# A change to a kernel

A Trainium2 kernel in Tile. Each change is traced through the code before it is run; then its result is given, and at the end why.

## The inputs

From the reference program:

~~~python
D_MODEL = 1024
BATCH = 1
SEQ = 512
DEPTH = 1
HEAD_DIM = 64
N_DIFF_HEADS = D_MODEL // 256
DIFF_WIDTH = N_DIFF_HEADS * 2 * HEAD_DIM
N_NAT_HEADS = D_MODEL // 128
NAT_WIDTH = N_NAT_HEADS * HEAD_DIM
MIX_WIDTH = DIFF_WIDTH + NAT_WIDTH
GRID_W = 64
NAT_KH_MAX = 8
NAT_KW = 16
Q_BLOCK = 128
N_EXPERTS = 32
TOP_K = 4
D_FF_EXPERT = D_MODEL
SWIGLU_LIMIT = 7.0
SWIGLU_ALPHA = 1.702
MOE_BLOCK = 128
RMS_EPS = 1e-6
kernel_name = "hybrid_diffattn_natten_moe_encoder"
_drawn_inputs = setup_inputs
def setup_inputs(seed: int = 0) -> dict:
    key = jax.random.key(seed)
    ks = jax.random.split(key, 24)
    f32 = jnp.float32
    D, F = D_MODEL, D_FF_EXPERT
    n = lambda k, shape, s: jax.random.normal(k, shape, f32) * s
    return {
        "x": n(ks[0], (BATCH, SEQ, D), 1.0),
        "c": n(ks[1], (BATCH, D), 1.0),
        "w_ada": n(ks[2], (DEPTH, D, 6 * D), 0.5 * D ** -0.5),
        "b_ada": n(ks[3], (DEPTH, 6 * D), 0.02),
        "g_pre_mix": 1.0 + n(ks[4], (DEPTH, D), 0.02),
        "g_post_mix": 1.0 + n(ks[5], (DEPTH, D), 0.02),
        "w_in": n(ks[6], (DEPTH, D, 3 * MIX_WIDTH), D ** -0.5),
        "w_out": n(ks[7], (DEPTH, MIX_WIDTH, D), MIX_WIDTH ** -0.5),
        "lam_q1": n(ks[8], (DEPTH, HEAD_DIM), 0.1),
        "lam_k1": n(ks[9], (DEPTH, HEAD_DIM), 0.1),
        "lam_q2": n(ks[10], (DEPTH, HEAD_DIM), 0.1),
        "lam_k2": n(ks[11], (DEPTH, HEAD_DIM), 0.1),
        "g_subln": 1.0 + n(ks[12], (DEPTH, 2 * HEAD_DIM), 0.02),
        "nat_rpb": n(ks[13], (DEPTH, N_NAT_HEADS, 2 * NAT_KH_MAX - 1, 2 * NAT_KW - 1), 0.02),
        "g_pre_ffn": 1.0 + n(ks[14], (DEPTH, D), 0.02),
        "g_post_ffn": 1.0 + n(ks[15], (DEPTH, D), 0.02),
        "w_router": n(ks[16], (DEPTH, D, N_EXPERTS), D ** -0.5),
        "b_router": n(ks[17], (DEPTH, N_EXPERTS), 0.01),
        "w1": n(ks[18], (DEPTH, N_EXPERTS, D, 2 * F), D ** -0.5),
        "b1": n(ks[19], (DEPTH, N_EXPERTS, 2 * F), 0.01),
        "w2": n(ks[20], (DEPTH, N_EXPERTS, F, D), F ** -0.5),
        "b2": n(ks[21], (DEPTH, N_EXPERTS, D), 0.01),
    }
def setup_inputs(seed=0):
    import zlib
    import numpy as np
    out = dict(_drawn_inputs(seed))
    spreads = {}
    factors = {'g_pre_mix': 4.667,
     'g_post_mix': 4.234,
     'lam_k1': 6.26,
     'lam_q2': 6.278,
     'g_subln': 3.871,
     'nat_rpb': 8.0,
     'g_post_ffn': 8.0,
     'b_router': 3.171,
     'b1': 8.0,
     'b2': 8.0}
    for name, (base, spread) in spreads.items():
        noise = np.random.default_rng([zlib.crc32(name.encode()), seed]).standard_normal(out[name].shape)
        drawn = base * np.exp(spread * noise) if base else spread * noise
        out[name] = __import__('jax').numpy.asarray(drawn.astype(out[name].dtype))
    for name, factor in factors.items():
        out[name] = (out[name] * factor).astype(out[name].dtype)
    return out
~~~

## The kernel

This version passes the check below. Parts that the changes do not touch are left out, as marked.

~~~python
from contextlib import ExitStack
import concourse.bass as bass
import concourse.tile as tile
from concourse import mybir
from concourse._compat import with_exitstack
from concourse.masks import make_identity
F32 = mybir.dt.float32
F32R = mybir.dt.float32r
BF16 = mybir.dt.bfloat16
I32 = mybir.dt.int32
U32 = mybir.dt.uint32
AF = mybir.ActivationFunctionType
ALU = mybir.AluOpType
AX = mybir.AxisListType
PSUM = bass.MemoryType.PSUM
DRAM = bass.MemoryType.DRAM
P = 128
D = 1024
L = 512
KT = D // P
NT = L // P
NE = 32
TOPK = 4
EPS = 1e-6
NEG = -1.0e30
LAM_INIT = 0.2
MAXOVER = 16
RING_A = 4
RING_B = 4
NDYN = 2
@with_exitstack
def encoder_layer(ctx: ExitStack, tc: tile.TileContext, x, c, w_ada, b_ada, g_pre_mix, g_post_mix,
# ... lines 33 to 35 left out
    ENG = mybir.EngineType
    xr = x[0].rearrange("(r i c) d -> i r c d", r=8, i=4)
    outr = out[0].rearrange("(r i c) d -> i r c d", r=8, i=4)
    cp = ctx.enter_context(tc.tile_pool(name="cp", bufs=1))
    rawa = ctx.enter_context(tc.tile_pool(name="rawa", bufs=RING_A))
    drp = ctx.enter_context(tc.tile_pool(name="drp", bufs=1, space=DRAM))
    def split(hi, lo, src):
        nc.scalar.activation(hi, src, AF.Copy)
        nc.vector.tensor_tensor(out=lo, in0=src, in1=hi.bitcast(F32), op=ALU.subtract)
    def rsqrt(v, y, h, q):
        nc.vector.tensor_scalar(y.bitcast(I32), v.bitcast(I32), -0.5, 1597463007.0, ALU.mult, ALU.add)
        nc.vector.tensor_scalar(h, v, -0.5, None, ALU.mult)
        yield 1
        for i in range(3):
            nc.vector.tensor_mul(q, y, y)
            nc.vector.tensor_mul(q, q, h)
            nc.vector.scalar_tensor_tensor(out=v if i == 2 else y, in0=q, scalar=1.5, in1=y, op0=ALU.add, op1=ALU.mult)
            yield 1
    def rstd(pool, ss):
        n = ss.shape[-1]
        nc.vector.tensor_scalar(ss, ss, 1.0 / D, EPS, ALU.mult, ALU.add)
        w = pool.tile([P, 3, n], F32, name="rq")
        for _ in rsqrt(ss, w[:, 0, :], w[:, 1, :], w[:, 2, :]):
            pass
# ... lines 60 to 62 left out
    class Feed:
        def __init__(self):
            self.items, self.ready, self.n = [], [], 0
        def add(self, name, *srcs, ring=0):
            self.items.append((name, srcs, ring))
        def load(self):
# ... lines 69 to 72 left out
            w = rings[ring].tile([P, 2048], F32, tag="raw%d" % ring, name="raw")
# ... lines 74 to 87 left out
        def take(self, name):
            got, w = self.ready.pop(0)
            assert got == name, (got, name)
            return w
    feed = Feed()
    def add_ada(n):
        for h in range(2):
            feed.add("ada%d" % n, adaw[:, h * 4:h * 4 + 4, n * 512:(n + 1) * 512])
    def add_in(kind, g):
        col = (1536 if g >= 2 else 0) + (g % 2) * 256 + {"q": 0, "k": 512, "v": 1024}[kind]
        feed.add("%s%d" % (kind, g), winv[:, :, col:col + 256])
# ... lines 99 to 111 left out
    ident = cp.tile([P, P], F32, name="ident")
    make_identity(nc, ident)
    mod_d = drp.tile([4, 4 * D], F32, name="mod_d")
    x1 = cp.tile([P, NT, D], F32, name="x1")
    mixT = x1.rearrange("p t (k q) -> p k t q", k=KT)
    with ExitStack() as m:
        k1 = m.enter_context(tc.tile_pool(name="k1", bufs=1))
        k2 = m.enter_context(tc.tile_pool(name="k2", bufs=2))
        k3 = m.enter_context(tc.tile_pool(name="k3", bufs=3))
        pp = m.enter_context(tc.tile_pool(name="pp", bufs=2, space=PSUM))
        m.enter_context(tc.manual_schedule(engines={ENG.PE, ENG.SP}))
        st = m.enter_context(tc.tile_pool(name="st", bufs=1))
        rows = st.tile([4 * KT, P], F32, name="rows")
        for t in range(NT):
            nc.sync.dma_start(x1[:, t, :], xr[t])
            if t == 0:
                for n, src in enumerate((c[0], b_ada[0, D:2 * D], b_ada[0, 0:D], g_pre_mix[0])):
# ... lines 129 to 131 left out
        hTh = k1.tile([P, KT, L], F32R, name="hTh")
        hTl = k1.tile([P, KT, L], F32R, name="hTl")
        cz = k1.tile([P, KT, 32], F32, name="cz")
        def ada_chunk(n, tag):
            ps = pp.tile([P, 512], F32, tag=tag, name="adaps")
            for hk in range(2):
                wv = feed.take("ada%d" % n).rearrange("p (k n) -> p k n", k=4)
                for k in range(4):
                    nc.tensor.matmul(ps[k * 32:k * 32 + 32, :], cz[:, hk * 4 + k, :], wv[:, k, :],
                                     start=(hk == 0), stop=(hk == 1), skip_group_check=True)
                feed.load()
            part = k2.tile([P, 512], F32, name="part", bufs=1)
            nc.scalar.activation(part, ps, AF.Copy)
            return part
        if True:
            cps = pp.tile([P, 4, KT], F32, tag="O", name="cps")
            nc.tensor.transpose(cps.rearrange("p a k -> p (a k)"), rows, ident[:4 * KT, :4 * KT])
            cols = st.tile([P, 4, KT], F32, name="cols")
            nc.vector.tensor_copy(cols, cps)
            sg = st.tile([P, KT], F32, name="sg")
# ... lines 152 to 155 left out
            ss = st.tile([P, 2, NT], F32, name="ss")
            rs = st.tile([P, NT], F32, name="rs")
            for i in range(NT):
                for j in range(2):
                    jk = k2.tile([P, L], F32, tag="s0", name="jk", bufs=3)
# ... lines 161 to 163 left out
            def xturn(i):
                xt = x1[:, i, :]
                nc.vector.tensor_scalar_mul(xt, xt, rs[:, i:i + 1])
                for q in range(2):
                    tp = pp.tile([P, 4, P], F32, tag="T", name="tp")
                    for j in range(4):
                        k = 4 * q + j
                        nc.tensor.transpose(tp[:, j, :], xt[:, k * P:(k + 1) * P], ident)
                    nc.scalar.activation(xnT[:, 4 * q:4 * q + 4, i, :], tp, AF.Copy)
            ones = st.tile([P, 1], F32, name="ones")
            nc.gpsimd.memset(ones, 1.0)
            gs = st.tile([P, KT], F32, name="gs")
            sh = st.tile([P, KT], F32, name="sh")
            def modcol(n, hs, dst):
                part = ada_chunk(n, "mm")
                mcol = pp.tile([P, 4], F32, tag="O", name="mcol")
                for j in range(4):
                    nc.tensor.matmul(mcol[:, j:j + 1], part[:, j * P:(j + 1) * P], ones, start=True, stop=True)
                nc.vector.tensor_tensor(out=dst[:, hs], in0=mcol, in1=cols[:, 1 if dst is gs else 2, hs], op=ALU.add)
                if dst is gs:
                    nc.vector.scalar_tensor_tensor(out=gs[:, hs], in0=gs[:, hs], scalar=1.0, in1=cols[:, 3, hs],
                                                   op0=ALU.add, op1=ALU.mult)
            for hf in range(2):
                hs = slice(hf * 4, hf * 4 + 4)
                modcol(2 + hf, hs, gs)
                if hf == 0:
# ... lines 190 to 199 left out
        pi = k1.tile([P, 1], I32, name="pi")
        ci = k1.tile([P, 1], I32, name="ci")
        pf = k1.tile([P, 1], F32, name="pf")
        cf = k1.tile([P, 1], F32, name="cf")
        nc.gpsimd.iota(pi, pattern=[[0, 1]], base=0, channel_multiplier=1)
        nc.vector.tensor_scalar(ci, pi, 15, None, ALU.bitwise_and)
        nc.vector.tensor_copy(pf, pi)
        nc.vector.tensor_copy(cf, ci)
        posq = k1.tile([P, 1], F32, name="posq")
        nc.vector.tensor_scalar_mul(pf, pf, 4.0)
        nc.vector.scalar_tensor_tensor(out=posq, in0=cf, scalar=-3.0, in1=pf, op0=ALU.mult, op1=ALU.add)
        dist = k1.tile([P, 7 * P], F32, name="dist")
        nc.gpsimd.iota(dist.rearrange("p (a r c) -> p a r c", a=7, r=8), pattern=[[-16, 7], [-64, 8], [-1, 16]], base=48,
                       channel_multiplier=0, allow_small_or_imprecise_dtypes=True)
        nc.vector.tensor_scalar(dist, dist, posq, None, ALU.add)
        nc.vector.scalar_tensor_tensor(out=dist, in0=dist, scalar=-1.0, in1=dist, op0=ALU.mult, op1=ALU.max)
        mask = k1.tile([P, 7 * P], F32, name="mask")
        mlo = k1.tile([P, 3], F32, name="mlo")
        nc.vector.tensor_scalar(mlo[:, 0:1], cf, 8.0, None, ALU.add)
        nc.vector.tensor_scalar(mlo[:, 1:2], cf, -8.0, 0.0, ALU.add, ALU.max)
        nc.vector.tensor_scalar(mlo[:, 2:3], cf, 8.0, 8.0, ALU.min, ALU.add)
        wnd = k2.tile([P, 7 * P], F32, tag="tab", name="wnd", bufs=3)
        MOFF = (0, 3 * P, 5 * P)
        for n, nb in ((0, 3), (1, 2), (2, 2)):
            sl = slice(MOFF[n], MOFF[n] + nb * P)
            nc.gpsimd.iota(wnd[:, sl].rearrange("p (a r c) -> p a r c", a=nb, r=8), pattern=[[16, nb], [0, 8], [1, 16]],
                           base=0, channel_multiplier=0, allow_small_or_imprecise_dtypes=True)
            nc.vector.tensor_scalar(wnd[:, sl], wnd[:, sl], mlo[:, n:n + 1], None, ALU.subtract)
            nc.vector.tensor_scalar(mask[:, sl], wnd[:, sl], 0.0, NEG, ALU.is_lt, ALU.mult)
            nc.vector.tensor_scalar(wnd[:, sl], wnd[:, sl], 16.0, NEG, ALU.is_ge, ALU.mult)
            nc.vector.tensor_add(mask[:, sl], mask[:, sl], wnd[:, sl])
        lv = k2.tile([P, 4, 64], F32, tag="s0", name="lv", bufs=3)
        for n, a in enumerate((lam_q1, lam_k1, lam_q2, lam_k2)):
            nc.gpsimd.dma_start(lv[:, n, :], bass.AP(a.tensor, a.offset, [[0, P], [1, 64]]))
        le = k1.tile([P, 2], F32, name="le")
        lj = k1.tile([P, 64], F32, name="lj")
# ... lines 236 to 238 left out
        en = k1.tile([P, 2], F32, name="en")
        ei = k1.tile([P, 2], I32, name="ei")
        er = k1.tile([P, 2], F32, name="er")
        nc.vector.tensor_scalar(en, le, 1.4426950408889634, 127.0, ALU.mult, ALU.min)
        nc.vector.tensor_scalar(ei, en, -126.0, None, ALU.max)
        nc.vector.tensor_copy(en, ei)
        nc.vector.scalar_tensor_tensor(out=er, in0=en, scalar=-0.693359375, in1=le, op0=ALU.mult, op1=ALU.add)
        nc.vector.scalar_tensor_tensor(out=er, in0=en, scalar=2.12194440e-4, in1=er, op0=ALU.mult, op1=ALU.add)
        nc.vector.tensor_scalar(er, er, -1.0, 1.0, ALU.max, ALU.min)
        nc.vector.tensor_scalar_mul(le, er, 1.0 / 40320)
        for cf_ in (1.0 / 5040, 1.0 / 720, 1.0 / 120, 1.0 / 24, 1.0 / 6, 0.5, 1.0):
# ... lines 250 to 253 left out
        lam2 = k1.tile([P, 2], F32, name="lam2")
# ... lines 255 to 257 left out
        onesr = k1.tile([P, P], F32R, name="onesr")
        nc.gpsimd.memset(onesr.bitcast(F32), 1.0 / P)
        gsub = k1.tile([P, 1], F32, name="gsub")
        nc.gpsimd.dma_start(gsub, g_subln[0].rearrange("(p o) -> p o", o=1))
        nc.vector.tensor_scalar_mul(gsub, gsub, 1.0 - LAM_INIT)
        RW = 1536
        rpb_d = drp.tile([8, 16, 64], F32, name="rpb_d")
        rpb_q = drp.tile([8, P * RW], F32, name="rpb_q")
        rz = k1.tile([P, 64], F32, name="rz")
        def rpb_rows():
            nc.gpsimd.memset(rz, 0.0)
            for h in range(8):
                nc.gpsimd.dma_start(rz[h * 16:h * 16 + 15, 16:47], nat_rpb[0, h])
            nc.gpsimd.dma_start(rpb_d.rearrange("h r u -> (h r) u"), rz)
        def rpb_skew(h):
            nc.sync.dma_start(bass.AP(rpb_q.tensor, rpb_q.offset + h * P * RW, [[16 * RW + 64, 8], [RW + 1, 16], [1, 1024]]),
                                bass.AP(rpb_d.tensor, rpb_d.offset + h * 1024, [[0, 8], [0, 16], [1, 1024]]))
        def win(name):
            w = feed.take(name)
            wh = k2.tile([P, KT, 256], F32R, tag="wh", name="wh")
            wl = k2.tile([P, KT, 256], F32R, tag="wl", name="wl")
            wv = w.rearrange("p (k n) -> p k n", k=KT)
            for hs in (slice(0, 4), slice(4, 8)):
                split(wh[:, hs, :], wl[:, hs, :], wv[:, hs, :])
            feed.load()
            return wh, wl
        def three(ps, ah, al, bh, bl, k, n):
            nc.tensor.matmul(ps, ah, bh, start=(k == 0), stop=False)
            nc.tensor.matmul(ps, al, bh, start=False, stop=False)
            nc.tensor.matmul(ps, ah, bl, start=False, stop=(k == n - 1))
        vals, qks = {}, {}
        def subln(h):
            def tmp(tag, bufs):
                return k2.tile([P, NT, P], F32, tag=tag, name="sub", bufs=bufs)
# ... lines 292 to 294 left out
            sqh = k2.tile([P, NT, P], F32R, tag="sqh", name="sqh", bufs=1)
            sql = k2.tile([P, NT, P], F32R, tag="sql", name="sql", bufs=1)
# ... lines 297 to 299 left out
            ps = pp.tile([P, NT, P], F32, tag="T", name="ps")
            nc.tensor.matmul(ps, onesr, sqh, start=True, stop=False)
            nc.tensor.matmul(ps, onesr, sql, start=False, stop=True)
            nc.vector.tensor_scalar(v, ps, EPS, None, ALU.add)
            y, hh, q = tmp("sy", 1), tmp("sqh", 1), tmp("sql", 1)
# ... lines 305 to 309 left out
        def stream():
            def half(ps, w, mt, kk):
                cs = slice(mt * P, (mt + 1) * P)
                for k in range(4 * kk, 4 * kk + 4):
                    three(ps, w[0][:, k, cs], w[1][:, k, cs], hTh[:, k, :], hTl[:, k, :], k, KT)
            def ada(n):
                part = ada_chunk(n, "mm")
                nc.gpsimd.dma_start(mod_d[:, (n - 4) * 512:(n - 3) * 512],
                                    part.rearrange("(q r) n -> q r n", q=4)[:, 0, :])
            wv = win("v0")
            wq = win("q0")
            for g in range(4):
                vh = k2.tile([P, NT, 256], F32R, name="vh")
                vl = k2.tile([P, NT, 256], F32R, name="vl")
                for t in range(NT):
                    ps = pp.tile([P, 512], F32, tag="mm", name="ps")
                    ts = slice(t * P, (t + 1) * P)
                    for k in range(KT):
                        three(ps[:, :256], hTh[:, k, ts], hTl[:, k, ts], wv[0][:, k, :], wv[1][:, k, :], k, KT)
                    split(vh[:, t, :], vl[:, t, :], ps[:, :256])
                    yield False
                vals[g] = (vh, vl)
                wk = win("k%d" % g)
                for mt in range(2):
                    qk = []
                    for n, w in enumerate((wq, wk)):
                        ps = pp.tile([P, 512], F32, tag="mm", name="ps")
                        half(ps, w, mt, 0)
                        yield False
                        half(ps, w, mt, 1)
                        qh = k2.tile([P, L], F32R, tag="qh%d" % n, name="qh")
                        ql = k2.tile([P, L], F32R, tag="ql%d" % n, name="ql")
# ... lines 342 to 353 left out
                        if n == 0:
                            yield False
                    qks[2 * g + mt] = qk
                    yield True
                    ada(4 + 2 * g + mt)
                    yield False
        def softmax_num(S, T, ncol, mx, sums, tag):
            s = k2.tile([P, L], F32, tag=tag, name="s", bufs=3)
            s = s[:, :ncol]
            nc.vector.tensor_tensor_reduce(out=s, in0=S, in1=T, scale=-1.0, scalar=3.0e38, op0=ALU.add, op1=ALU.min,
                                           accum_out=mx)
            nc.scalar.activation(s, s, AF.Exp, bias=mx, scale=-1.0, accum_out=sums)
            return s
        def scores(qk, r, qt, ks):
            qh, ql, kh, kl = qk
            S = pp.tile([P, 512], F32, tag="S", name="S")
            n = ks.stop - ks.start
            q = slice(qt * P, (qt + 1) * P)
            three(S[:, :n], qh[r, q], ql[r, q], kh[r, ks], kl[r, ks], 0, 1)
            return S[:, :n]
        tabs = {}
        class Diff:
            halves = {}
            def __init__(self, tau, qt):
                self.tau, self.qt, self.key = tau, qt, tau
            def table(self):
                tab = tabs[self.key] = k2.tile([P, 7 * P], F32, tag="tab", name="tab", bufs=3)
                nc.gpsimd.tensor_scalar_mul(tab, dist, -(2.0 ** (-2 * (self.tau + 1))))
            def score(self):
                qt, tab = self.qt, tabs[self.key]
                mx = k3.tile([P, 2], F32, name="mx", bufs=4)
                sm = k3.tile([P, 2], F32, name="sm", bufs=4)
                pm = []
                for mm in range(2):
                    S = scores(qks[self.tau], slice(mm * 64, mm * 64 + 64), qt, slice(0, L))
                    pm.append(softmax_num(S, tab[:, (3 - qt) * P:(3 - qt) * P + L], L, mx[:, mm:mm + 1], sm[:, mm:mm + 1],
                                          "s%d" % mm))
                nc.vector.reciprocal(sm, sm)
# ... lines 392 to 396 left out
            def turn(self):
                if self.qt % 2 == 0:
                    Diff.halves[self.tau, self.qt // 2] = (k2.tile([P, 4, 256], F32R, name="pth"),
                                                           k2.tile([P, 4, 256], F32R, name="ptl"))
                pth, ptl = Diff.halves[self.tau, self.qt // 2]
                tp = pp.tile([P, 4, P], F32, tag="T", name="tp")
                for j in range(4):
                    nc.tensor.transpose(tp[:, j, :], self.p[:, j * P:(j + 1) * P], ident)
                qs = slice((self.qt % 2) * P, (self.qt % 2 + 1) * P)
                split(pth[:, :, qs], ptl[:, :, qs], tp)
            def value(self):
                if self.qt % 2 == 0:
                    return
                hf, tau = self.qt // 2, self.tau
                es = slice((tau % 2) * P, (tau % 2 + 1) * P)
                vh, vl = vals[tau // 2]
                pth, ptl = Diff.halves.pop((tau, hf))
                O = pp.tile([P, 512], F32, tag="O", name="O")
                for j in range(4):
                    three(O[:, :256], vh[:, j, es], vl[:, j, es], pth[:, j, :], ptl[:, j, :], j, 4)
                nc.scalar.activation(mixT[:, tau, 2 * hf:2 * hf + 2], O[:, :256].rearrange("p (t q) -> p t q", t=2), AF.Copy)
        SPAN = ((0, 2, 3 * P), (0, 3, 0), (1, 3, 0), (2, 2, 5 * P))
        class Nat:
            def __init__(self, tau, n):
                self.tau, self.hh, self.hf = tau, n // 2, n % 2
                self.h = (tau - 4) * 2 + self.hh
                self.key = 4 + self.h
            def table(self):
                rb = k2.tile([P, 8, 64], F32, name="rb", bufs=1)
                nc.gpsimd.dma_start(rb, bass.AP(rpb_q.tensor, rpb_q.offset + self.h * P * RW + 7 * 64 + 15,
                                                [[RW, P], [64, 8], [1, 64]]))
                tab = tabs[self.key] = k2.tile([P, 7 * P], F32, tag="tab", name="tab", bufs=3)
                for n, (off, lo) in enumerate(((0, 0), (3 * P, 16), (5 * P, 0))):
                    nb = 3 if n == 0 else 2
                    sl = slice(off, off + nb * P)
                    nc.gpsimd.tensor_tensor(
                        out=tab[:, sl].rearrange("p (a r c) -> p a r c", a=nb, r=8),
                        in0=mask[:, sl].rearrange("p (a r c) -> p a r c", a=nb, r=8),
                        in1=rb[:, :, lo:lo + nb * 16].rearrange("p r (a c) -> p a r c", a=nb), op=ALU.add)
            def score(self):
                hh, hf = self.hh, self.hf
                self.p = []
                mx = k3.tile([P, 2], F32, name="mx", bufs=4)
                sm = k3.tile([P, 2], F32, name="sm", bufs=4)
                for qq in range(2):
                    j0, nb, off = SPAN[2 * hf + qq]
                    S = scores(qks[self.tau], slice(hh * 64, hh * 64 + 64), 2 * hf + qq, slice(j0 * P, (j0 + nb) * P))
                    self.p.append(softmax_num(S, tabs[self.key][:, off:off + nb * P], nb * P, mx[:, qq:qq + 1],
                                              sm[:, qq:qq + 1], "s%d" % qq))
                nc.vector.reciprocal(sm, sm)
                for qq in range(2):
                    nc.vector.tensor_scalar_mul(self.p[qq], self.p[qq], sm[:, qq:qq + 1])
            def turn(self):
                pth, ptl = self.pt = (k2.tile([P, 4, 256], F32R, name="pth"), k2.tile([P, 4, 256], F32R, name="ptl"))
                for qq in range(2):
                    j0, nb, off = SPAN[2 * self.hf + qq]
                    tp = pp.tile([P, 4, P], F32, tag="T", name="tp")
                    for j in range(nb):
                        nc.tensor.transpose(tp[:, j, :], self.p[qq][:, j * P:(j + 1) * P], ident)
                    qs = slice(qq * P, (qq + 1) * P)
                    jl = j0 - self.hf
                    split(pth[:, jl:jl + nb, qs], ptl[:, jl:jl + nb, qs], tp[:, :nb, :])
            def value(self):
# ... lines 460 to 462 left out
                hcol = (tau % 2) * 2 + hh
                es = slice(hcol * 64, hcol * 64 + 64)
                O = pp.tile([P, 512], F32, tag="O", name="O")
                both, one = ((0, 1), 2) if hf == 0 else ((1, 2), 0)
                for n, j in enumerate(both):
                    three(O[:64, :256], vh[:, hf + j, es], vl[:, hf + j, es], pth[:, j, :], ptl[:, j, :], n, 3)
                qs = slice(P, 2 * P) if hf == 0 else slice(0, P)
                three(O[:64, qs], vh[:, hf + one, es], vl[:, hf + one, es], pth[:, one, qs], ptl[:, one, qs], 2, 3)
                nc.scalar.activation(mixT[hh * 64:hh * 64 + 64, tau, 2 * hf:2 * hf + 2],
# ... lines 472 to 476 left out
        def project(n=None):
            nonlocal tiles
            while n is None or n > 0:
                ready = next(b, None)
                if ready is None:
                    return
                tiles += ready
                if n is None and ready:
                    return
                n = None if n is None else n - 1
# ... lines 487 to 517 left out
    rings.append(ctx.enter_context(tc.tile_pool(name="rawb", bufs=RING_B)))
    wp = ctx.enter_context(tc.tile_pool(name="wp", bufs=4))
    xp = ctx.enter_context(tc.tile_pool(name="xp", bufs=1))
    gf = xp.tile([P, D], F32, name="gf")
    sel = xp.tile([P, NT, NE], BF16, name="sel")
    gate = xp.tile([P, NT, NE], F32, name="gate")
    over_i = xp.tile([P, MAXOVER + 1], I32, name="over_i")
    h2_d = drp.tile([L, D], F32, name="h2_d")
    def dyn(w, n, cut):
        def src():
            return cut(w[0, bass.ds(over_reg[n], 1)])
        return src
# ... lines 530 to 551 left out
    def bcast(eng, dst, src, n=D):
        eng.dma_start(dst, bass.AP(src.tensor, src.offset, [[0, P], [1, n]]))
    with ExitStack() as m:
        o1 = m.enter_context(tc.tile_pool(name="o1", bufs=1))
        o2 = m.enter_context(tc.tile_pool(name="o2", bufs=2))
        op = m.enter_context(tc.tile_pool(name="op", bufs=2, space=PSUM))
        m.enter_context(tc.manual_schedule(engines={ENG.PE, ENG.SP}))
        wo = []
        for q in range(4):
            w = feed.take("wo")
            wh = wp.tile([P, 2048], F32R, tag="wh", name="wh")
            wl = wp.tile([P, 2048], F32R, tag="wl", name="wl")
            split(wh, wl, w)
            wo.append((wh, wl))
        msum = o1.tile([P, 4, 32], F32, name="msum")
        mb = o1.tile([P, 32], F32, name="mb")
        mod_r = drp.tile([4 * D], F32, name="mod_r")
# ... lines 569 to 573 left out
        gp = o1.tile([P, D], F32, name="gp")
        a2 = o1.tile([P, D], F32, name="a2")
        s2 = o1.tile([P, D], F32, name="s2")
        for n, (dst, g) in enumerate(((gp, g_post_mix), (s2, None), (a2, g_pre_ffn), (gf, g_post_ffn))):
            bcast(nc.sync, dst, mod_r[n * D:(n + 1) * D])
            if g is None:
                continue
            gv = o1.tile([P, D], F32, tag="tmp", name="gv")
            bcast(nc.sync, gv, g[0])
            if n == 2:
                nc.gpsimd.tensor_scalar_add(dst, dst, 1.0)
            nc.gpsimd.tensor_mul(dst, dst, gv)
        wr = o1.tile([P, KT, NE], F32, name="wr")
        wrh = o1.tile([P, KT, NE], F32R, name="wrh")
        wrl = o1.tile([P, KT, NE], F32R, name="wrl")
        nc.sync.dma_start(wr, w_router[0].rearrange("(k p) e -> p k e", p=P))
        split(wrh, wrl, wr)
        br = o1.tile([P, NE], F32, name="br")
        nc.sync.dma_start(br, bass.AP(b_router.tensor, b_router.offset, [[0, P], [1, NE]]))
        for _ in range(RING_A + RING_B):
            feed.load()
        h2s = {}
        def project_out(t):
            mix = op.tile([P, D], F32, tag="mix", name="mix")
            mhl = []
            for q in range(2):
                mh = o2.tile([P, 4, P], F32R, tag="mh", name="mh", bufs=3)
                ml = o2.tile([P, 4, P], F32R, tag="ml", name="ml", bufs=3)
                split(mh, ml, mixT[:, 4 * q:4 * q + 4, t])
                mhl.append((mh, ml))
            nc.gpsimd.dma_start(x1[:, t, :], xr[t])
            st = o2.tile([P, 4], F32, name="st")
            for n in range(2):
                ps = mix[:, n * 512:(n + 1) * 512]
                for k in range(KT):
                    wh, wl = wo[k // 2]
                    mh, ml = mhl[k // 4]
                    sl = slice((k % 2) * D + n * 512, (k % 2) * D + n * 512 + 512)
                    nc.tensor.matmul(ps, mh[:, k % 4, :], wh[:, sl], start=(k == 0), stop=False)
                    nc.tensor.matmul(ps, ml[:, k % 4, :], wh[:, sl], start=False, stop=False)
                    nc.tensor.matmul(ps, mh[:, k % 4, :], wl[:, sl], start=False, stop=(k == KT - 1))
            h2 = o2.tile([P, D], F32, tag="h2", name="h2")
            for n in range(2):
# ... lines 617 to 620 left out
            tmp = o1.tile([P, D], F32, tag="tmp", name="tmp")
            for n in range(2):
                ns = slice(n * 512, (n + 1) * 512)
                nc.vector.scalar_tensor_tensor(out=tmp[:, ns], in0=mix[:, ns], scalar=st[:, 0:1], in1=gp[:, ns], op0=ALU.mult,
                                               op1=ALU.mult)
                nc.vector.tensor_add(x1[:, t, ns], x1[:, t, ns], tmp[:, ns])
                nc.scalar.activation(h2[:, ns], x1[:, t, ns], AF.Square, accum_out=st[:, 2 + n:3 + n])
            nc.vector.tensor_add(st[:, 2:3], st[:, 2:3], st[:, 3:4])
            rstd(o2, st[:, 2:3])
            for n in range(2):
                ns = slice(n * 512, (n + 1) * 512)
                nc.vector.scalar_tensor_tensor(out=h2[:, ns], in0=x1[:, t, ns], scalar=st[:, 2:3], in1=a2[:, ns], op0=ALU.mult,
                                               op1=ALU.mult)
                nc.vector.tensor_add(h2[:, ns], h2[:, ns], s2[:, ns])
            nc.gpsimd.dma_start(h2_d[t * P:(t + 1) * P, :], h2)
            h2s[t] = h2
        def route(t):
            h2 = h2s.pop(t)
            lg = op.tile([P, NE], F32, tag="lg", name="lg")
            for q in range(2):
                tp = op.tile([P, 4, P], F32, tag="T", name="tp")
                hh = o2.tile([P, 4, P], F32R, tag="hh", name="hh")
                hl = o2.tile([P, 4, P], F32R, tag="hl", name="hl")
                for j in range(4):
                    k = q * 4 + j
                    nc.tensor.transpose(tp[:, j, :], h2[:, k * P:(k + 1) * P], ident)
                split(hh, hl, tp)
                for j in range(4):
                    k = q * 4 + j
                    nc.tensor.matmul(lg, hh[:, j, :], wrh[:, k, :], start=(k == 0), stop=False)
                    nc.tensor.matmul(lg, hl[:, j, :], wrh[:, k, :], start=False, stop=False)
                    nc.tensor.matmul(lg, hh[:, j, :], wrl[:, k, :], start=False, stop=(k == KT - 1))
            lo = o2.tile([P, NE], F32, name="lo")
            nc.vector.tensor_add(lo, lg, br)
            m8 = o2.tile([P, 8], F32, name="m8")
            nc.vector.max(m8, lo)
            gt = o2.tile([P, NE], F32, name="gt")
            ngt = o2.tile([P, 1], F32, name="ngt")
            eq = o2.tile([P, 2, 16 + NE], F32, name="eq")
            nc.gpsimd.memset(eq, 0.0)
            nc.vector.tensor_scalar(gt, lo, m8[:, 3:4], None, ALU.is_gt, ALU.add, accum_out=ngt)
            nc.vector.tensor_scalar(eq[:, 0, 16:], lo, m8[:, 3:4], None, ALU.is_equal)
            e0 = o2.tile([P, NE], F32, name="e0")
            nc.vector.tensor_copy(e0, eq[:, 0, 16:])
            a = 0
            for s in (1, 2, 4, 8, 16):
                nc.vector.tensor_add(eq[:, 1 - a, 16:], eq[:, a, 16:], eq[:, a, 16 - s:16 + NE - s])
                a = 1 - a
            nc.vector.tensor_scalar(eq[:, a, 16:], eq[:, a, 16:], ngt, 4.0, ALU.add, ALU.is_le)
            nc.vector.tensor_mul(e0, e0, eq[:, a, 16:])
            nc.vector.tensor_add(sel[:, t, :], gt, e0)
            nm = o2.tile([P, 1], F32, name="nm")
            nc.vector.tensor_scalar_mul(nm, m8[:, 0:1], -1.0)
            nc.scalar.activation(lo, lo, AF.Exp, bias=nm)
            gsum = o2.tile([P, 1], F32, name="gsum")
            nc.vector.scalar_tensor_tensor(out=lo, in0=lo, scalar=1.0, in1=sel[:, t, :], op0=ALU.mult, op1=ALU.mult,
                                           accum_out=gsum)
            nc.vector.reciprocal(gsum, gsum)
            nc.vector.tensor_scalar_mul(gate[:, t, :], lo, gsum)
        for t in range(NT):
            project_out(t)
            if t:
                route(t - 1)
        route(NT - 1)
    y_d = drp.tile([TOPK * L, D], F32, name="y_d")
    with ExitStack() as m:
        e1 = m.enter_context(tc.tile_pool(name="e1", bufs=1))
        e2 = m.enter_context(tc.tile_pool(name="e2", bufs=2))
        e3 = m.enter_context(tc.tile_pool(name="e3", bufs=4))
        ph = m.enter_context(tc.tile_pool(name="ph", bufs=4, space=PSUM))
        py = m.enter_context(tc.tile_pool(name="py", bufs=1, space=PSUM))
        pt = m.enter_context(tc.tile_pool(name="pt", bufs=2, space=PSUM))
        tri = e1.tile([P, P], BF16, name="tri")
        allone = e1.tile([P, P], BF16, name="allone")
        nc.gpsimd.memset(allone, 1.0)
        nc.gpsimd.memset(tri, 1.0)
        nc.gpsimd.affine_select(out=tri, in_=tri, pattern=[[1, P]], compare_op=ALU.is_gt, fill=0.0, base=0,
                                channel_multiplier=-1)
        slotno = e1.tile([P, P], BF16, name="slotno")
        nc.gpsimd.iota(slotno, pattern=[[1, P]], base=0, channel_multiplier=0, allow_small_or_imprecise_dtypes=True)
        auxc = e1.tile([P, NT, 2], BF16, name="auxc")
        nc.gpsimd.iota(auxc[:, :, 0], pattern=[[0, NT]], base=0, channel_multiplier=1, allow_small_or_imprecise_dtypes=True)
        nc.gpsimd.iota(auxc[:, :, 1], pattern=[[P, NT]], base=-4096, channel_multiplier=0, allow_small_or_imprecise_dtypes=True)
        erow = e1.tile([P, NE], F32, name="erow")
        nc.gpsimd.iota(erow, pattern=[[1, NE]], base=0, channel_multiplier=0, allow_small_or_imprecise_dtypes=True)
        rowe = e1.tile([P, 2], F32, name="rowe")
        nc.gpsimd.memset(rowe, -1.0)
        for r in range(4):
            nc.gpsimd.iota(rowe[r * NE:(r + 1) * NE, r // 2:r // 2 + 1], pattern=[[0, 1]], base=0, channel_multiplier=1,
                           allow_small_or_imprecise_dtypes=True)
        zrow = e1.tile([P, P], F32, name="zrow")
        nc.gpsimd.memset(zrow, 0.0)
        gx = e1.tile([P, D], F32, name="gx")
        nc.gpsimd.memset(gx, 0.0)
        bias = e1.tile([P, 1536], F32R, name="bias")
        for n in range(2):
            bt = e1.tile([P, 768], F32, tag="g", name="bt")
            for r in range(2):
                lo, hi = slice(r * NE, (r + 1) * NE), slice((2 + r) * NE, (3 + r) * NE)
                nc.gpsimd.dma_start(bt[lo], b1[0, :, n * 768:(n + 1) * 768])
                if n == 0:
                    nc.gpsimd.dma_start(bt[hi, :512], b1[0, :, 1536:2048])
                    nc.gpsimd.dma_start(bt[hi, 512:], b2[0, :, 0:256])
                else:
# ... lines 725 to 727 left out
            for r in (1, 3):
                rs = slice(r * NE, (r + 1) * NE)
                nc.vector.tensor_tensor(out=bs[rs], in0=bt[rs], in1=bs[rs].bitcast(F32), op=ALU.subtract)
        ps = pt.tile([P, 512], F32, tag="tp", name="ps")
        for t in range(NT):
            for u in range(t):
                nc.tensor.matmul(ps[:, t * NE:(t + 1) * NE], allone, sel[:, u, :], start=(u == 0), stop=False)
            nc.tensor.matmul(ps[:, t * NE:(t + 1) * NE], tri, sel[:, t, :], start=(t == 0), stop=True)
        for u in range(NT):
            nc.tensor.matmul(ps[:, NT * NE:(NT + 1) * NE], allone, sel[:, u, :], start=(u == 0), stop=(u == NT - 1))
        pos = e1.tile([P, NT, NE], F32, name="pos")
        cnt = e1.tile([P, NE], F32, name="cnt")
# ... lines 740 to 743 left out
        auxr = e1.tile([P, NT, NE, 4], BF16, name="auxr")
        def prefix(src, shape):
            buf = [e1.tile(shape[:-1] + [16 + NE], F32, name="pf%d" % i) for i in range(2)]
            for b in buf:
                nc.gpsimd.memset(b, 0.0)
            nc.vector.tensor_copy(buf[0][..., 16:], src)
            a = 0
            for s in (1, 2, 4, 8, 16):
                nc.vector.tensor_add(buf[1 - a][..., 16:], buf[a][..., 16:], buf[a][..., 16 - s:16 + NE - s])
                a = 1 - a
            return buf[a][..., 16:]
        def destinations():
            rank = prefix(sel, [P, NT, NE])
            nc.vector.tensor_scalar(auxr[:, :, :, 0], rank, -1.0, float(L), ALU.add, ALU.mult)
            grest = e1.tile([P, NT, NE], F32, tag="pw", name="grest")
            nc.vector.tensor_copy(auxr[:, :, :, 1], gate)
            nc.vector.tensor_tensor(out=grest, in0=gate, in1=auxr[:, :, :, 1], op=ALU.subtract)
            nc.vector.tensor_copy(auxr[:, :, :, 2], grest)
            nc.vector.tensor_tensor(out=auxr[:, :, :, 3], in0=grest, in1=auxr[:, :, :, 2], op=ALU.subtract)
        over_e = e1.tile([P, MAXOVER], F32, name="over_e")
        over_b = e1.tile([P, MAXOVER], F32, name="over_b")
        def further_blocks():
            nblk = e1.tile([P, NE], F32, name="nblk")
            ntmp = e1.tile([P, NE], F32, name="ntmp")
# ... lines 768 to 772 left out
            uno = e1.tile([P, MAXOVER, NE], F32, tag="y", name="uno")
            nc.gpsimd.iota(uno, pattern=[[1, MAXOVER], [0, NE]], base=0, channel_multiplier=0,
                           allow_small_or_imprecise_dtypes=True)
            endb = bass.AP(ends.tensor, ends.offset, [ends.ap[0], [0, MAXOVER], ends.ap[-1]])
            nblb = bass.AP(nblk.tensor, nblk.offset, [nblk.ap[0], [0, MAXOVER], nblk.ap[-1]])
            before = e1.tile([P, MAXOVER, NE], F32, tag="g", name="before")
# ... lines 779 to 783 left out
            nc.vector.tensor_scalar(over_b, over_b, 1.0, 128.0, ALU.add, ALU.mult)
            nc.vector.tensor_scalar(over_i[:, :MAXOVER], over_e, NE - 1.0, None, ALU.min)
            nc.vector.tensor_scalar(over_i[:, MAXOVER:], ends[:, NE - 1:NE], float(NDYN), None, ALU.max)
        def further(ecol, bcol):
            pick = e1.tile([P, NE], F32, name="pick")
            nc.vector.tensor_scalar(pick, erow, ecol, None, ALU.is_equal)
            pw = e1.tile([P, NT, NE], F32, name="pw")
            posu = e2.tile([P, NT], F32, name="posu")
            auxu = e2.tile([P, NT, 4], BF16, name="auxu")
            auxf = e1.tile([P, NT, 4], F32, name="auxf")
# ... lines 794 to 802 left out
        class Unit:
            def __init__(self, posu, auxu, ecol):
                self.posu, self.auxu, self.ecol, self.gxb = posu, auxu, ecol, gx
            def slots(self):
                self.oh = e2.tile([P, NT, P], BF16, name="oh", bufs=1)
                for t in range(NT):
                    nc.vector.tensor_scalar(self.oh[:, t, :], slotno, self.posu[:, t:t + 1], None, ALU.is_equal)
                self.sl = e3.tile([P, 2, P], F32R, name="sl")
                for h in range(2):
                    nc.vector.tensor_scalar(self.sl[:, h, :], zrow, rowe[:, h:h + 1], self.ecol, ALU.add, ALU.is_equal)
            def gather(self):
                ps = pt.tile([P, 512], F32, tag="tp", name="ps")
                for t in range(NT):
                    nc.tensor.matmul(ps[:, :2], self.oh[:, t, :], auxc[:, t, :], start=(t == 0), stop=(t == NT - 1))
                ls = e2.tile([P, 2], F32, name="ls")
                nc.scalar.activation(ls, ps[:, :2], AF.Copy)
                ri = e2.tile([P, 1], I32, name="ri")
                self.rf = e2.tile([P, 1], F32, name="rf")
                nc.gpsimd.tensor_scalar(self.rf, ls[:, 0:1], 4096.0, ls[:, 1:2], ALU.add, ALU.add)
                nc.gpsimd.tensor_copy(ri, self.rf)
                nc.gpsimd.indirect_dma_start(self.gxb, None, h2_d, bass.IndirectOffsetOnAxis(ap=ri.bitcast(U32), axis=0),
                                             bounds_check=L - 1, oob_is_err=False)
            def dest(self):
                ps = pt.tile([P, 512], F32, tag="tp", name="ps")
                for t in range(NT):
                    nc.tensor.matmul(ps[:, :4], self.oh[:, t, :], self.auxu[:, t, :], start=(t == 0), stop=(t == NT - 1))
                ls = e2.tile([P, 4], F32, name="ld")
                nc.scalar.activation(ls, ps[:, :4], AF.Copy)
                self.yi = e3.tile([P, 1], I32, name="yi")
                self.gt = e3.tile([P, 1], F32, name="gt")
                nc.gpsimd.tensor_scalar(self.yi, self.rf, ls[:, 0:1], None, ALU.add)
                nc.gpsimd.tensor_scalar(self.gt, ls[:, 1:2], ls[:, 2:3], ls[:, 3:4], ALU.add, ALU.add)
            def xt(self, q):
                if q == 0:
                    self.xh = e2.tile([P, KT, P], F32R, name="xh")
                    self.xl = e2.tile([P, KT, P], F32R, name="xl")
                self.turn(self.gxb, self.xh, self.xl, q)
            def gt_(self, q):
                if q == 0:
                    self.gh = e1.tile([P, KT, P], F32R, tag="gTh", name="gh")
                    self.gl = e1.tile([P, KT, P], F32R, tag="gTl", name="gl")
                self.turn(self.g, self.gh, self.gl, q)
            def turn(self, src, hi, lo, q):
                tp = pt.tile([P, 4, P], F32, tag="tp", name="tp")
                for j in range(4):
                    k = q * 4 + j
                    nc.tensor.transpose(tp[:, j, :], src[:, k * P:(k + 1) * P], ident)
                split(hi[:, q * 4:q * 4 + 4, :], lo[:, q * 4:q * 4 + 4, :], tp)
            def up(self, k, wh, wl):
                if k == 0:
                    self.hp = [ph.tile([P, 512], F32, tag="hp", name="hp") for _ in range(4)]
                    for n in range(4):
                        nc.tensor.matmul(self.hp[n], self.sl[:, n // 3, :], bias[:, n % 3 * 512:(n % 3 + 1) * 512], start=True,
                                         stop=False)
                for a, w in ((self.xh, wh), (self.xl, wh), (self.xh, wl)):
                    for n in range(4):
                        nc.tensor.matmul(self.hp[n], a[:, k, :], w[:, n * 512:(n + 1) * 512], start=False,
                                         stop=(k == KT - 1 and w is wl))
            def glu_a(self, n):
                if n == 0:
                    self.g = e1.tile([P, D], F32, tag="g", name="g")
                gs = self.g[:, n * 256:(n + 1) * 256]
                hv = self.hp[n].rearrange("p (f two) -> p f two", two=2)
                self.lin = e2.tile([P, 256], F32, name="lin", bufs=1)
                self.sg = e2.tile([P, 256], F32, name="sg", bufs=1)
                nc.vector.tensor_scalar(gs, hv[:, :, 0], 7.0, None, ALU.min)
                nc.scalar.activation(self.sg, gs, AF.Sigmoid, scale=1.702)
                nc.vector.tensor_scalar(self.lin, hv[:, :, 1], 7.0, -7.0, ALU.min, ALU.max)
            def glu_b(self, n):
                gs = self.g[:, n * 256:(n + 1) * 256]
                nc.vector.scalar_tensor_tensor(out=gs, in0=self.lin, scalar=1.0, in1=gs, op0=ALU.add, op1=ALU.mult)
                nc.vector.tensor_mul(gs, gs, self.sg)
            def down(self, q, wh, wl):
                if q == 0:
                    self.yp = py.tile([P, D], F32, tag="yp", name="yp")
                    for n in range(2):
                        nc.tensor.matmul(self.yp[:, n * 512:(n + 1) * 512], self.sl[:, 1, :],
                                         bias[:, (n + 1) * 512:(n + 2) * 512], start=True, stop=False)
                for j in range(2):
                    k = 2 * q + j
                    for a, w in ((self.gh, wh), (self.gl, wh), (self.gh, wl)):
                        for n in range(2):
                            nc.tensor.matmul(self.yp[:, n * 512:(n + 1) * 512], a[:, k, :],
                                             w[:, j * D + n * 512:j * D + (n + 1) * 512], start=False,
                                             stop=(k == KT - 1 and w is wl))
            def scatter(self):
                y = e1.tile([P, D], F32, tag="y", name="y")
                nc.scalar.activation(y, self.yp, AF.Copy, scale=self.gt)
                nc.gpsimd.indirect_dma_start(y_d, bass.IndirectOffsetOnAxis(ap=self.yi.bitcast(U32), axis=0), y, None,
                                             bounds_check=TOPK * L - 1, oob_is_err=False)
        un = {}
        for e in range(NE):
            un[e] = Unit(pos[:, :, e], auxr[:, :, e, :], erow[:, e:e + 1])
        parts = {}
        def prepare_hi(i):
            if i < len(steps):
                w = feed.take(i)
                wh = wp.tile([P, 2048], F32R, tag="wh", name="wh")
                nc.scalar.activation(wh, w, AF.Copy)
                parts[i] = (w, wh)
        def prepare_lo(i):
            if i < len(steps):
                w, wh = parts[i]
                wl = wp.tile([P, 2048], F32R, tag="wl", name="wl")
                nc.vector.tensor_tensor(out=wl, in0=w, in1=wh.bitcast(F32), op=ALU.subtract)
                parts[i] = (wh, wl)
                feed.load()
        LEAD = 3
        with tc.manual_schedule():
# ... lines 912 to 924 left out
            for n in range(NDYN):
                over_reg[NE + n] = nc.sync.value_load(over_i[0:1, n:n + 1], min_val=0, max_val=NE - 1)
            for i, (e, s) in enumerate(steps):
                cur, old = un.get(e), un.get(e - 1)
# ... lines 929 to 963 left out
        with tc.For_i(NDYN, n_over, 1) as u:
            er = nc.sync.value_load(over_i[0:1, bass.ds(u, 1)], min_val=0, max_val=NE - 1)
            ecol = e1.tile([P, 1], F32, name="ecol")
            bcol = e1.tile([P, 1], F32, name="bcol")
# ... lines 968 to 975 left out
            def pair(src):
                w = rings[1].tile([P, 2048], F32, tag="raw1", name="raw")
                nc.sync.dma_start(w if len(src.shape) == 2 else w.rearrange("p (k n) -> p k n", k=2), src)
                wh = wp.tile([P, 2048], F32R, tag="wh", name="wh")
                wl = wp.tile([P, 2048], F32R, tag="wl", name="wl")
                split(wh, wl, w)
                return wh, wl
# ... lines 983 to 987 left out
            uu.gt_(0)
            uu.gt_(1)
            for q in range(4):
                uu.down(q, *pair(w2[0, bass.ds(er, 1), q * 256:(q + 1) * 256, :].rearrange("o (k p) n -> p (o k) n", p=P)))
            uu.scatter()
    with ExitStack() as m:
        f4 = m.enter_context(tc.tile_pool(name="f4", bufs=3))
        f2 = m.enter_context(tc.tile_pool(name="f2", bufs=2))
        for t in range(NT):
            ys = []
            for k in range(TOPK):
                y = f4.tile([P, D], F32, tag="yk%d" % k, name="yk")
                nc.sync.dma_start(y, y_d[k * L + t * P:k * L + (t + 1) * P, :])
                ys.append(y)
            st = f2.tile([P, 2], F32, name="st")
            for k in range(1, TOPK):
                for n in range(2):
                    ns = slice(n * 512, (n + 1) * 512)
                    nc.vector.tensor_add(ys[0][:, ns], ys[0][:, ns], ys[k][:, ns])
            for n in range(2):
                ns = slice(n * 512, (n + 1) * 512)
                nc.scalar.activation(ys[1][:, ns], ys[0][:, ns], AF.Square, accum_out=st[:, n:n + 1])
            nc.vector.tensor_add(st[:, 0:1], st[:, 0:1], st[:, 1:2])
            rstd(f2, st[:, 0:1])
            o = f2.tile([P, D], F32, name="o")
            for n in range(2):
                ns = slice(n * 512, (n + 1) * 512)
                nc.vector.scalar_tensor_tensor(out=ys[0][:, ns], in0=ys[0][:, ns], scalar=st[:, 0:1], in1=gf[:, ns],
                                               op0=ALU.mult, op1=ALU.mult)
                nc.vector.tensor_add(o[:, ns], ys[0][:, ns], x1[:, t, ns])
            nc.scalar.dma_start(outr[t], o)
_INS = ['x', 'c', 'w_ada', 'b_ada', 'g_pre_mix', 'g_post_mix', 'w_in', 'w_out', 'lam_q1', 'lam_k1', 'lam_q2', 'lam_k2',
        'g_subln', 'nat_rpb', 'g_pre_ffn', 'g_post_ffn', 'w_router', 'b_router', 'w1', 'b1', 'w2', 'b2']
_OUTS = [((1, L, D), 'float32')]
def kernel(**inputs):
# ... lines 1023 to 1026 left out
    from concourse.bass_utils import run_bass_kernel_spmd as _run
    nc = _bacc.Bacc("TRN2", target_bir_lowering=False, num_devices=1)
    arrays, args = {}, []
    for name in _INS:
        a = _np.ascontiguousarray(inputs[name])
        arrays[f"in_{name}_dram"] = a
        args.append(nc.dram_tensor(f"in_{name}_dram", a.shape, _mybir.dt.from_np(a.dtype), kind="ExternalInput").ap())
    for i, (shape, dtype) in enumerate(_OUTS):
        dt = _mybir.dt.from_np(_np.dtype(dtype))
        args.append(nc.dram_tensor(f"out_{i}_dram", shape, dt, kind="ExternalOutput").ap())
# ... lines 1037 to 1041 left out
~~~

## The check

Each version is built for the chip and then run in the instruction-level simulator with its race detector on. The run must end, and the outputs must be finite and agree with the reference within bounds. A version can fail by a data race, a semaphore race, a deadlock, NaN or inf, wrong values, a read of memory that it has not written, or a refusal by the build. The simulator fills memory that was never written with NaN and refuses most reads of bytes that still belong to an earlier tile. Tile gives a tile its slot at its first write; tiles of one tag take their slots in the order in which the code first writes them, while other ready work may be reordered; a deadlock over slots is found when the kernel is built. The race detector takes semaphore waits and drains, with what follows from them, as order. Queue order serves between TensorE's matmuls and transposes, except in the row-tile case below; on another engine it does not order a compute instruction's write after an earlier compute instruction's read, whatever the distance. It also counts as data races, when nothing orders them, two engines on one PSUM bank and 32-partition quadrant, reads included; two matmuls from different row tiles of one tiling mode into one bank and quadrant; and two Pool instructions in which different Q7 cores both read or both write the same 16 partitions, the cores being counted from each operand's start partition. A wait on an engine's compute instruction covers its earlier compute instructions. Most reads of SBUF or PSUM bytes last written under another tensor's name are refused, padding included.

## Change 1, to the kernel above

~~~diff
--- before.py
+++ after.py
@@ -682,7 +682,7 @@
             if t:
                 route(t - 1)
         route(NT - 1)
-    y_d = drp.tile([TOPK * L, D], F32, name="y_d")
+    y_d = drp.tile([TOPK * L+100, D], F32, name="y_d")
     with ExitStack() as m:
         e1 = m.enter_context(tc.tile_pool(name="e1", bufs=1))
         e2 = m.enter_context(tc.tile_pool(name="e2", bufs=2))
@@ -889,7 +889,8 @@
                 y = e1.tile([P, D], F32, tag="y", name="y")
                 nc.scalar.activation(y, self.yp, AF.Copy, scale=self.gt)
                 nc.gpsimd.indirect_dma_start(y_d, bass.IndirectOffsetOnAxis(ap=self.yi.bitcast(U32), axis=0), y, None,
-                                             bounds_check=TOPK * L - 1, oob_is_err=False)
+                                             bounds_check=100000, oob_is_err=True,
+ compute_op=ALU.add)
         un = {}
         for e in range(NE):
             un[e] = Unit(pos[:, :, e], auxr[:, :, e, :], erow[:, e:e + 1])
~~~

### Trace

1. The hunks, in order.
 - Hunk 1: `y_d` grows from `[TOPK * L, D]` = [2048, 1024] to [2148, 1024] float32 in the DRAM pool `drp`, bufs=1. No SBUF, PSUM or tag changes.
 - Hunk 2: the scatter in `Unit.scatter` goes from `bounds_check=TOPK * L - 1, oob_is_err=False` to `bounds_check=100000, oob_is_err=True`, and gains `compute_op=ALU.add`. It touches `y_d`, `self.yi` and `y`.

2. Hunk 1, size and readers. The 100 added rows are 100 × 4096 = 409,600 bytes of DRAM, small against HBM. The printed reader is `y_d[k * L + t * P:k * L + (t + 1) * P, :]`; its first trip (k=0, t=0) reads rows 0..127 and its last (k=3, t=3) reads rows 1920..2047. No reader reaches 2048..2147, so the padding alone is harmless.

3. Is the new operand legal for its engine? The Trainium skill's DMA page ties accumulate during DMA to SWDGE, that is, issue from GpSimd, and this is `nc.gpsimd.indirect_dma_start` with float32 on both sides, so there is no cast. It also treats indirect accumulate-add as an existing form. The added line sits inside open parentheses, so its one-space indent is no syntax error. Whether the builder compares 100000 with the 2148 rows is not printed; no verdict can rest on it.

4. Which indices reach the scatter? Follow Unit 0. `self.oh[:, t, :]` is `slotno == posu`, so slot column s is one-hot for the token at position s and all zero when expert 0 has no such token. In `gather`, `auxc[:, :, 0]` is the partition and `auxc[:, :, 1]` is 128·t − 4096.
 - Used slot, token 130 (t=1, p=2): the sums are 2 and −3968, and `rf = 2 + 4096 − 3968 = 130`.
 - Empty slot: both sums are 0, and `rf = 0 + 4096 + 0 = 4096`.

 The gather still skips that one by `bounds_check=L - 1, oob_is_err=False`.

5. Then `dest`: `self.yi = self.rf + ls[:, 0:1]`. For a used slot, `auxr[..., 0]` is (rank − 1)·512, so `yi` is 130, 642, 1154 or 1666 for rank 1 to 4, and at most 511 + 1536 = 2047. For an empty slot ls is 0 and `yi` stays 4096. So 4096 is the kernel's own marker for "drop this row", and the old bound 2047 with `oob_is_err=False` dropped it.

6. Does anything still drop it? The new test is 4096 > 100000, false, so the row is neither skipped nor reported by the bound, and `oob_is_err=True` never comes into play. The target is row 4096 of a tensor whose last row is 2147: byte offset 4096 × 4096 = 16,777,216 against a size of 2148 × 4096 = 8,798,208. That lies outside `y_d`. The extra 100 rows do not cover it.

7. Are there empty slots at all? 512 tokens × 4 choices = 2048 assignments; 32 main units × 128 slots = 4096 slots. At least 2048 slots are therefore empty, whatever the router draws. An average expert holds 64 tokens, so half of the rows of a typical scatter carry 4096. This includes, almost surely, the first unit's.

8. What does `compute_op=ALU.add` read? An accumulate reads its destination and then writes it. Who writes `y_d` before the first scatter? The printed uses are the `drp.tile` call, this scatter and the final `nc.sync.dma_start(y, y_d[...])`; no memset or zeroing DMA under that name appears. Even slot 0 of Unit 0, with a valid row below 2048, reads bytes never written, which the simulator fills with NaN. Each valid row is meant to receive exactly one addend, so NaN + y would stay NaN.

9. Repeated indices: all empty slots of one scatter name row 4096. The DMA page warns that duplicates within one accumulating DMA land only one addend, but that row is already outside the tensor. Between scatters Tile tracks both as accesses of `y_d` and supplies the semaphores. A race is not the leading worry, though the printed text does not show how the scheduler treats an accumulate's read.

10. Weighing. Two faults meet at the first scatter. One is an address at row 4096 past the end of a 2148-row tensor, certain by count over the units. The other is the accumulate's read of unwritten `y_d`, certain on the first valid row. Both are accesses to memory that the kernel does not own or never wrote. If the simulator let them through, NaN would follow; a builder refusal of the bound is possible but not shown. The forecast is a stop at the scatter for an out-of-bounds or unwritten access.

Verdict before the run: it reads memory that it has not written, or goes out of bounds (chance of passing: 2 in 100).

### Result

The version read memory that it had not written, or went out of bounds.

~~~text
IndexError: indirect indices [4096] address outside the 2199552-element indirect tensor and the bounds check lets them through
~~~

## Trying a fix

Step 6 found it: index 4096, the empty-slot mark, passes `bounds_check=100000` beside 2148 × 1024 = 2,199,552 elements. The mark needs a silent drop, so both arguments are at fault. Step 8's second fault also stands: `ALU.add` needs zeros in `y_d`, supplied from zeroed `gx`.

~~~diff
--- before.py
+++ after.py
@@ -713,4 +713,7 @@
         gx = e1.tile([P, D], F32, name="gx")
         nc.gpsimd.memset(gx, 0.0)
+        for n in range(TOPK * NT):
+            nc.gpsimd.dma_start(y_d[n * P:(n + 1) * P, :], gx)
+        nc.gpsimd.dma_start(y_d[TOPK * L:TOPK * L + 100, :], gx[:100, :])
         bias = e1.tile([P, 1536], F32R, name="bias")
         for n in range(2):
@@ -890,5 +893,5 @@
                 nc.scalar.activation(y, self.yp, AF.Copy, scale=self.gt)
                 nc.gpsimd.indirect_dma_start(y_d, bass.IndirectOffsetOnAxis(ap=self.yi.bitcast(U32), axis=0), y, None,
-                                             bounds_check=100000, oob_is_err=True,
+                                             bounds_check=TOPK * L + 99, oob_is_err=False,
  compute_op=ALU.add)
         un = {}
~~~

Index 4096 exceeds 2147 and is dropped; valid rows end at 2047. Sixteen stores of 128 rows and one of 100 zero all 2148 rows, and each valid row then receives one addend. Tile orders the stores before the scatters and before the gathers that rewrite `gx`. No SBUF is added. The remaining risk is how Tile and the race detector treat successive accumulates on `y_d`, and the many DMA waits at the first gather. Chance of passing: 85 in 100.

The patched version passed the check.

The pass confirms that a bound of 2147 with a silent drop handles the marker. The 17 zeroing stores, 16 of 128 rows and one of 100, are not proven needed: no run tested them alone. "both arguments are at fault" overstates: under 100000 `oob_is_err=True` never acted; it would fault only once the bound excludes 4096. Given up: the bound of 100000 and `oob_is_err=True`. The accumulate and the padding stay. The patched version was not run on a chip.

## Why change 1 failed

Every index that the bound lets through must lie inside the tensor. The rule comes from the code's arithmetic and the message. Before the change, `bounds_check=TOPK * L - 1, oob_is_err=False` held it by dropping the marker of the empty slots.

The second rule, which no run showed broken, is that an accumulate needs a defined start value. Before the change the scatter overwrote each row, so `y_d` needed none.

The address would be wrong on a chip too: the index lies below the bound it is given, and the row starts 7,979,008 bytes past the end of `y_d`. Whether bytes of another tensor are overwritten or the DMA aborts is not run; the Trainium skill's hang guide names an invalid address as a likely cause of an abort.

The trace in hindsight. The forecast was right, and steps 5 and 6 decided it; both recount correctly. Step 4 assumed that absent tokens match no slot, though the lines forming `pos` are left out; the index in the message bears this out. The doubt in steps 3 and 10, a builder refusal of the bound, is settled: the kernel ran far enough to hold index values. The second fault, the accumulate onto unwritten `y_d` in step 8, was not shown by the failing run. The patched version lacks it, since its stores from `gx` zero all 2148 rows before the scatters.

To carry over. When a change loosens the bound of an indirect DMA, compute every index that the old bound was dropping on purpose, here the marker 4096, and compare it with the tensor's row count. If it also adds an accumulate, find who first writes the destination.
